# A change to a kernel

A Trainium2 kernel in raw Bass. Each change is traced through the code before it is run; then its result is given, and at the end why.

## The inputs

From the reference program:

~~~python
D_MODEL = 2048
BATCH = 1
SEQ = 256
DEPTH = 1
GRID_W = 64
CTX_LEN = 256
F32 = jnp.float32
HY_WIDTH = D_MODEL
HY_ORDER = 2
HY_SHORT = 3
HY_BANDS = 16
HY_EMB = 2 * HY_BANDS + 1
HY_FFN = 64
HY_MIN_DECAY = math.log(1e-2) / 1.5
HY_MAX_DECAY = math.log(1e-2) / 0.3
SSD_INNER = 2 * D_MODEL
SSD_HEAD_DIM = 64
SSD_HEADS = SSD_INNER // SSD_HEAD_DIM
SSD_STATE = 128
SSD_GROUPS = 8
SSD_HPG = SSD_HEADS // SSD_GROUPS
SSD_CONV = 3
SSD_CHUNK = 128
SSD_CONV_DIM = SSD_INNER + 2 * SSD_GROUPS * SSD_STATE
OFF_X = HY_ORDER * HY_WIDTH + HY_WIDTH
OFF_B = OFF_X + SSD_INNER
OFF_C = OFF_B + SSD_GROUPS * SSD_STATE
OFF_DT = OFF_C + SSD_GROUPS * SSD_STATE
OFF_Z = OFF_DT + 2 * SSD_HEADS
OFF_GATE = OFF_Z + SSD_INNER
N_COLS = OFF_GATE + 2 * D_MODEL
PEER_HEADS = 8
PEER_NKEYS = 128
PEER_EXPERTS = PEER_NKEYS * PEER_NKEYS
PEER_TOPK = 16
PEER_DKEY = 256
PEER_BLOCK = 128
DEEPNORM_ALPHA = (2.0 * DEPTH) ** 0.25
DEEPNORM_BETA = (8.0 * DEPTH) ** -0.25
~~~

The reference program's inputs, by name, type and shape:

~~~text
x: float32 [1, 256, 2048]
c: float32 [1, 2048]
ctx: float32 [1, 256, 2048]
c_ctx: float32 [2048]
ada_w: float32 [1, 2048, 12288]
ada_b: float32 [1, 12288]
w_in: float32 [1, 2048, 20608]
hy_conv_w: float32 [1, 3, 6144]
hy_conv_b: float32 [1, 6144]
hy_ffn_w1: float32 [1, 33, 64]
hy_ffn_b1: float32 [1, 64]
hy_freq1: float32 [1, 64]
hy_ffn_w2: float32 [1, 64, 64]
hy_ffn_b2: float32 [1, 64]
hy_freq2: float32 [1, 64]
hy_ffn_w3: float32 [1, 64, 4096]
hy_skip: float32 [1, 2, 2048]
ssd_conv_w: float32 [1, 3, 6144]
ssd_conv_b: float32 [1, 6144]
ssd_a_log: float32 [1, 2, 64]
ssd_dt_bias: float32 [1, 2, 64]
ssd_d: float32 [1, 2, 64]
ssd_norm_w: float32 [1, 4096]
w_branch_hy: float32 [1, 2048, 2048]
w_branch_ssd: float32 [1, 4096, 2048]
w_out: float32 [1, 2048, 2048]
ln1_g: float32 [1, 2048]
ln1_b: float32 [1, 2048]
peer_wq: float32 [1, 2048, 2048]
peer_subkeys: float32 [1, 8, 2, 128, 128]
peer_u: float32 [1, 16384, 2048]
peer_v: float32 [1, 16384, 2048]
ln2_g: float32 [1, 2048]
ln2_b: float32 [1, 2048]
~~~

## The kernel

This version passes the check below. Parts that the changes do not touch are left out, as marked.

~~~python
from contextlib import ExitStack
import numpy as np
import concourse.bass as bass
from concourse import mybir
ALU = mybir.AluOpType
ACT = mybir.ActivationFunctionType
AX = mybir.AxisListType.X
F32 = mybir.dt.float32
U32 = mybir.dt.uint32
P = 128
D = 2048
T = 256
TT = T // P
KT = D // P
# ... lines 15 to 21 left out
HALF = P // 2
CH = 512
NCHUNK = D // CH
ORDER = 2
PH, NKEY, TOPK = 8, 128, 16
ALPHA = 2.0 ** 0.25
# ... lines 28 to 38 left out
SQ_TILES = 16
# ... lines 40 to 45 left out
START_Q = START_OUT + N_OUT
# ... lines 47 to 53 left out
        self.sem, self.base, self.k, self.per, self.it = sem, 0, 0, 0, None
# ... lines 55 to 63 left out
    def inc(self, ins):
        ins.then_inc(self.sem, 1)
        self.k += 1
        return self.now()
# ... lines 68 to 80 left out
    for _ in range(2):
# ... lines 82 to 94 left out
        def sem(name):
            handle = ctx.enter_context(nc.semaphore(name))
            m.spent.append(handle.num)
            return handle
        ps = m.ps
# ... lines 100 to 102 left out
        stats = sb("stats", [P, 2 * TT, 4, 6])
        mv = sb("mv", [P, 2 * TT, 2])
# ... lines 105 to 128 left out
        first = sem("first_small_loaded")
# ... lines 130 to 153 left out
        st = sem("dve_step")
# ... lines 155 to 458 left out
def block_b(nc, m, d):
    with ExitStack() as ctx:
        def sb(name, shape, dt=F32):
            return ctx.enter_context(nc.sbuf_tensor(name, shape, dt))
        m.spent_by_b = []
        def sem(name):
            handle = ctx.enter_context(nc.semaphore(name))
            m.spent_by_b.append(handle.num)
            return handle
        ps = m.ps
# ... lines 469 to 496 left out
        wend, after, ones_t = (chain[:, T * n:T * n + T] for n in range(12, 15))
# ... lines 498 to 506 left out
        var = sb("var", [P, T])
        rstd = sb("rstd", [P, T])
        ntmp = sb("ntmp", [P, T])
# ... lines 510 to 543 left out
        var_v = sem("y_variance")
# ... lines 545 to 553 left out
        st = sem("b_dve_step")
        with nc.Block() as block:
# ... lines 556 to 702 left out
                    def deviation():
                        act.wait_ge(var_v, g + 1)
                        nc.scalar.activation(rstd[:], var[:], ACT.Sqrt).then_inc(sd_a, 1)
# ... lines 706 to 740 left out
            def _(v):
# ... lines 742 to 790 left out
                for dst, lo in ((cum, 0), (after, T)):
                    for t in range(TT):
                        at, src = dst[:, t * P:(t + 1) * P], du[:, lo + t * P:lo + (t + 1) * P]
# ... lines 794 to 927 left out
            def _(pe):
# ... lines 929 to 1045 left out
def gate_products(nc, pe, m, c, k, which, done=True):
# ... lines 1047 to 1087 left out
def block_c(nc, m, d):
    with ExitStack() as ctx:
        def sb(name, shape, dt=F32):
            return ctx.enter_context(nc.sbuf_tensor(name, shape, dt))
        def sem(name):
            return ctx.enter_context(nc.semaphore(name))
        ps = m.ps
# ... lines 1095 to 1127 left out
        out_v = sem("hyena_gated")
# ... lines 1129 to 1135 left out
        with nc.Block() as block:
            @block.sync
            def _(sp):
# ... lines 1139 to 1176 left out
            def _(pool):
# ... lines 1178 to 1187 left out
            def _(act):
# ... lines 1189 to 1220 left out
            def _(v):
# ... lines 1222 to 1256 left out
                def chunk(c, final):
# ... lines 1258 to 1306 left out
                    for t in range(TT):
# ... lines 1308 to 1311 left out
                        cols = slice(t * P, (t + 1) * P)
                        for g in range(2):
                            last = nc.vector.tensor_tensor(m.yhy[:, span(CT * c + 2 * g, 2), cols], half[:, g], u[:, g, 4:6, cols], ALU.mult)
# ... lines 1315 to 1322 left out
            def _(pe):
# ... lines 1324 to 1388 left out
        mm = nc.tensor.matmul(m.ps[:, bank, :], m.mT[:, k, t * P:(t + 1) * P], m.ring[:, slot, kk * CH:(kk + 1) * CH],
                              start=(k == 0), stop=(k == KT - 1))
    mm.then_inc(m.w_used, 1)
def block_d(nc, m, d):
    with ExitStack() as ctx:
        def sb(name, shape, dt=F32):
            return ctx.enter_context(nc.sbuf_tensor(name, shape, dt))
        def sem(name):
            return ctx.enter_context(nc.semaphore(name))
        ps = m.ps
# ... lines 1399 to 1410 left out
        gated = sem("outputs_gated")
# ... lines 1412 to 1414 left out
        TILES = (HALF_HY, HALF_SS)
        FIRST = [0, HALF_HY, HALF_HY + HALF_SS, 2 * HALF_HY + HALF_SS]
        PAIR = 2 * CH
# ... lines 1418 to 1432 left out
        with nc.Block() as block:
            @block.sync
            def _(sp):
# ... lines 1436 to 1441 left out
            def _(act):
# ... lines 1443 to 1459 left out
                def spread(n, src, s):
                    act.dma_start(m.u_rows[:, n, :].rearrange("p (o n) -> p o n", o=1),
                                  src.rearrange("(o a) n -> o (a n)", o=1).unsqueeze(0).to_broadcast([P, 1, D])).then_inc(s, 16)
# ... lines 1463 to 1479 left out
            def _(v):
# ... lines 1481 to 1501 left out
                def gates_at(p, t, c):
                    cols = p * PAIR + c * CH
# ... lines 1504 to 1537 left out
                done = 2
                for g in range(4):
# ... lines 1540 to 1549 left out
                    done = end + 1
# ... lines 1551 to 1554 left out
            def _(pe):
                def products(g, i, which=range(7), done=True):
                    ss = SUMS[g][1]
                    n = FIRST[g] + i
                    first, last = i == 0, i == TILES[ss] - 1
# ... lines 1560 to 1588 left out
                def turn(p, t, half, to_bank):
                    pe.wait_ge(gated, 12 * (p + 1))
                    for k in range(4):
                        cols = p * PAIR + (4 * half + k) * P
# ... lines 1593 to 1620 left out
def block_ef(nc, m, d):
    with ExitStack() as ctx:
        def sb(name, shape, dt=F32):
            return ctx.enter_context(nc.sbuf_tensor(name, shape, dt))
        def sem(name):
            return ctx.enter_context(nc.semaphore(name))
        ps = m.ps
        UNITS = TT * PH
        NB = 4
        HB = 2 * PH
        PAIRS_OF = PH * TOPK
        ROWS = UNITS * TOPK
        HALF_D = D // 2
        h2 = m.yhy[:].rearrange("p a b -> p (a b)").rearrange("p (t n) -> p t n", n=D)
        gate_rows = m.gates[:].rearrange("p a b -> p (a b)").rearrange("p (s n) -> p s n", n=D)
        u_slot = [m.u_rows[:, n, :] for n in range(SLOTS)] + [m.h[:, t, :] for t in range(TT)]
        NU = len(u_slot)
# ... lines 1638 to 1640 left out
        N_HOME = len(homes)
        turned_rows = sb("turned_rows", [P, 4, CH])
        tmp = turned_rows[:, 0:2, :]
        stats = sb("e_stats", [P, TT, 4, 6])
        mv = sb("e_mv", [P, TT, 2])
        var = sb("e_var", [P, TT])
        rstd = sb("e_rstd", [P, TT])
        ntmp = sb("e_ntmp", [P, TT])
# ... lines 1649 to 1655 left out
        keys = sb("keys", [P, HB, NKEY])
        scores = sb("scores", [P, UNITS * 2, NKEY])
        gate = sb("expert_gate", [P, ROWS])
        eidx = sb("expert_indices", [P, ROWS], U32)
        key_idx = sb("key_indices", [P, 2, ROWS])
        iota = sb("iota", [P, NKEY])
# ... lines 1662 to 1667 left out
        pos = sb("top_position", [P, TOPK], U32)
        bidxf = sb("best_index_f", [P, 2, TOPK])
        rank = sb("rank", [P, 2, TOPK], U32)
        rankf = sb("rank_f", [P, 2, TOPK])
        arg = sb("softmax_arg", [P, TOPK])
        ex = sb("softmax_exp", [P, TOPK])
        ssum = sb("softmax_sum", [P, 1])
        idle = sb("idle", [P, 16])
        dots = sb("dots", [P, 2, TOPK])
# ... lines 1677 to 1683 stand in the diff
            (m.u_rows[:].rearrange("p s n -> p (s n)"), m.mT[:].rearrange("p a b -> p (a b)")))]
        v_tile = m.yhy[:].rearrange("p a b -> p (a b)").rearrange("p (s n) -> p s n", n=HALF_D)
        NVT = 4
        scores_rows = scores[:].rearrange("p a b -> p (a b)")
# ... lines 1688 to 1697 stand in the diff
        st = sem("e_dve_step")
        mix_r = sem("mix_read")
        mix_v = sem("mix_gated")
        var_v = sem("e_variances")
# ... lines 1702 to 1719 left out
        home_in = [sem(f"query_weights_home_{n}_loaded") for n in range(N_HOME)]
        home_used = sem("query_weight_homes_used")
        idx_v = sem("indices_ready")
        u_in = [sem(f"u_row_{n}_gathered") for n in range(NU)]
        pool_step = sem("pool_steps")
        dot_v = sem("dots_by_dve")
        turn_p = sem("u_row_quarters_turned")
        turn_a = sem("u_row_quarters_copied")
        dot_p = sem("dots_by_pe")
        diag_v = sem("pe_dots_taken")
        gel_a = sem("gelu_done")
# ... lines 1731 to 1737 stand in the diff
        acc_v = sem("v_rows_added")
# ... lines 1739 to 1774 stand in the diff
        for c, u in ((2, 0), (3, 2)):
            at = [(u, 1), (u, 2), (u, 3), (u + 1, 0), (u + 1, 1), (u + 1, 2), (u + 1, 3), (u + 1, 3)]
            for where, piece in zip(at, later_pieces(c)):
                PIECES.setdefault(where, []).append(piece)
# ... lines 1779 to 1786 left out
        with nc.Block() as block:
            @block.sync
            def _(sp):
                for dst, src in ((sc2, d.mod_rows[2 * KT:3 * KT]), (sh2, d.mod_rows[KT:2 * KT])):
                    sp.dma_start(dst.rearrange("p (o n) -> p o n", o=1),
                                 src.rearrange("(o a) n -> o (a n)", o=1).unsqueeze(0).to_broadcast([P, 1, D])).then_inc(mods_in, 16)
                sp.dma_start(iota[:], d.iota).then_inc(small, 16)
                def store_h(t):
                    sp.wait_ge(h_fin, t + 1)
                    sp.dma_start(d.h_rows[:, t, :], m.h[:, t, :]).then_inc(h_st[t], 16)
                for n in range(RING + OUT_EARLY, N_OUT + SQ_TILES - N_HOME):
                    sp.wait_ge(m.w_used, START_OUT + n - RING + 1)
                    src = d.w_out[OUT_ORDER[n]] if n < N_OUT else d.w_q[n - N_OUT + (N_HOME if n >= N_OUT + 4 else 0)]
                    sp.dma_start(m.ring[:, n % RING, :], src).then_inc(m.w_full[n % RING], 16)
                    if n == 26:
                        store_h(0)
                    if n == N_OUT:
                        sp.dma_start(keys[:].rearrange("p a b -> p (a b)"), d.keys.rearrange("p a b c -> p (a b c)")).then_inc(keys_in, 16)
# ... lines 1805 to 1810 left out
                for i in range(NKEY):
                    if i == 0:
                        sp.wait_ge(dot_v, dve_rows(ROWS // 2 - 1))
                    if i == 2:
                        sp.wait_ge(dot_v, N_DVE)
                    if i >= NVT:
                        sp.wait_ge(vt_used, i - NVT + 1)
                    sp.dma_start(v_tile[:, i % NVT, :], d.v_dense[i]).then_inc(vt_in[i % NVT], 16)
# ... lines 1819 to 1825 stand in the diff
                pool.wait_ge(mods_in, 32)
# ... lines 1827 to 1829 left out
                nc.gpsimd.tensor_tensor(h2[:, 0, :], h2[:, 0, :], sc2, ALU.mult).then_inc(h2_p, 1)
# ... lines 1831 to 1837 stand in the diff
                        row_taken(pool, j - NU)
                    elif j >= SLOTS:
                        pool.wait_ge(h_st[j - SLOTS], 16)
                        pool.wait_ge(h2_v, j - SLOTS + 1)
# ... lines 1842 to 1856 stand in the diff
                def root(dst, src):
                    n = next(roots)
                    act.wait_ge(var_v, n)
                    nc.scalar.activation(dst, src, ACT.Sqrt).then_inc(sd_a, 1)
                def of_tile(t):
                    root(rstd[:, t:t + 1], var[:, t:t + 1])
                def of_queries(group):
                    cols = slice(2 * group[0], 2 * group[-1] + 2)
                    root(qr[:, cols], qvar[:, cols])
                def columns_of(t, quarters):
                    for n in quarters:
                        act.wait_ge(h2_pe, 4 * t + n + 1)
                        for k in range(4):
                            i = 4 * n + k
                            nc.scalar.activation(m.mT[:, i, T + t * P:T + (t + 1) * P], ps[:, 6 + n % 2, k * P:(k + 1) * P], ACT.Identity,
                                                 bias=m.modc[:, 3 * KT + i, 0:1], scale=m.modc[:, 4 * KT + i, 0:1]).then_inc(h2_a, 1)
                def copy_queries(c, t):
                    if t == 0:
                        act.wait_ge(q_mm, c + 1)
                    elif c == 1:
                        act.wait_ge(home_used, 4)
                    else:
                        act.wait_ge(m.w_used, START_Q + 4 * c + 4 - (N_HOME if c else 0))
# ... lines 1880 to 1888 left out
                def copy_scores(n):
                    c, t = PAIRS[n]
                    act.wait_ge(sc_pe, n + 1)
                    nc.scalar.copy(scores[:, HB * t + 4 * c:HB * t + 4 * c + 4, :],
                                   ps[:, SCORE_BANK if n else 3, :].rearrange("p (a b) -> p a b", b=NKEY)).then_inc(sc_a, 1)
                def exps():
# ... lines 1895 to 1901 stand in the diff
                def copy_quarter(k, g):
                    act.wait_ge(turn_p, 4 * k + g + 1)
                    if k:
                        act.wait_ge(dot_p, k)
                    nc.scalar.copy(turned_rows[:, g, :], ps[:, g % 2, :]).then_inc(turn_a, 1)
# ... lines 1907 to 1914 stand in the diff
                    tokens = ps[:, 4 + k % 4, :].rearrange("p (a i) -> p a i", i=NKEY)
                    for half in range(2):
                        of = slice(half * HALF, (half + 1) * HALF)
                        nc.scalar.copy(W[t][half][:, :, 4 * n:4 * n + 4].rearrange("p i a -> p a i"), tokens[:, :, of]).then_inc(w_a, 1)
# ... lines 1919 to 1934 left out
                for u in range(UNITS):
                    for h in range(NB):
                        k = NB * u + h
                        if h == 1 and u:
                            gelu(u - 1)
# ... lines 1940 to 1948 stand in the diff
                                copy_queries(c, 0)
# ... lines 1950 to 1952 left out
                        done, new = turns_at(u, h - 1) if h else turns_at(u - 1, NB - 1)
                        if done is not None:
                            copy_scores(done)
                        if new is not None:
                            copy_columns(new)
                        if (u, h) == (PH, 3):
# ... lines 1959 to 1980 stand in the diff
                turn = iter(range(1, 20))
                def deviation(var_, rstd_, ntmp_):
                    v.wait_ge(sd_a, next(turn))
                    n = c.inc(nc.vector.reciprocal(rstd_, rstd_))
                    v.wait_ge(st, n)
                    newton_rsqrt(nc, v, c, rstd_, var_, ntmp_)
                def of_tile(t):
                    one = slice(t, t + 1)
                    n = c.inc(nc.vector.bn_aggr(mv[:, t, :], stats[:, t]))
                    v.wait_ge(st, n)
                    nc.vector.tensor_scalar(var[:, one], mv[:, t, 1:2], 1e-6, None, ALU.add).then_inc(var_v, 1)
# ... lines 1992 to 1997 left out
                def mix(t, n):
                    cols = slice(n * CH, (n + 1) * CH)
                    v.wait_ge(m.w_used, START_OUT + (16 + 4 * n + 4 if t else OUT_EARLY + 2 * n + 2))
                    nc.vector.tensor_tensor(tmp[:, n % 2, :], gt1[:, cols], ps[:, 4 + (n % 2 if t else n), :], ALU.mult).then_inc(mix_r, 1)
                    v.wait_ge(mix_r, 4 * t + n + 1)
                    nc.vector.scalar_tensor_tensor(m.h[:, t, cols], m.h[:, t, cols], ALPHA, tmp[:, n % 2, :], ALU.mult, ALU.add).then_inc(mix_v, 1)
# ... lines 2004 to 2007 left out
                def normalise_twice(t):
                    of_tile(t)
                    row = m.h[:, t, :]
# ... lines 2011 to 2086 left out
                def weigh(unit):
# ... lines 2088 to 2092 left out
                    n = cs.inc(nc.vector.tensor_scalar(gate[:, TOPK * unit:TOPK * unit + TOPK], ex[:], ssum[:], None, ALU.mult))
                    v.wait_ge(sel, n)
                def coefficients(u):
                    of_unit = slice(TOPK * u, TOPK * u + TOPK)
                    v.wait_ge(gel_a, u + 1)
                    nc.vector.tensor_tensor(gate[:, of_unit], gate[:, of_unit], gel[:], ALU.mult).then_inc(co_v, 1)
                def dot_row(j):
                    u, t = j // TOPK, j // (ROWS // TT)
                    v.wait_ge(u_in[j % NU], 16 * (j // NU) + 16)
# ... lines 2102 to 2108 stand in the diff
                        v.wait_ge(diag_v, k)
# ... lines 2110 to 2126 stand in the diff
                    nc.vector.tensor_tensor(h2[:, 1, :], h2[:, 1, :], sc2, ALU.mult).then_inc(h2_p, 1)
# ... lines 2128 to 2182 stand in the diff
                    v.wait_ge(m.h_in[t], 16)
                    for n in range(4):
# ... lines 2185 to 2197 left out
                for u in range(UNITS):
                    if u in (1, 3, 5, 6):
# ... lines 2200 to 2210 stand in the diff
                            elif h == 1:
                                rank_pairs(u + 1)
                            elif h == 2:
                                weigh(u + 1)
                        if h == 1:
                            if u:
# ... lines 2217 to 2231 stand in the diff
                    for kq in range(2, 4):
                        project_out_tile(nc, pe, m, OUT_EARLY + 2 * n + kq - 2, 0, 4 + n, kq)
                def project_out(n):
                    pe.wait_ge(mix_r, n + 1 if n < 2 else n + 3)
                    for kq in range(4):
                        project_out_tile(nc, pe, m, SQ_TILES + 4 * n + kq, 1, 4 + n % 2, kq)
# ... lines 2238 to 2246 left out
                def project_q(c, kq, t):
# ... lines 2248 to 2265 left out
                    if t == TT - 1:
                        mm.then_inc(home_used if 0 <= n < N_HOME else m.w_used, 1)
# ... lines 2268 to 2277 left out
                def score(n):
# ... lines 2279 to 2282 left out
                    for j in range(4):
                        mm = nc.tensor.matmul(ps[:, SCORE_BANK if n else 3, j * NKEY:(j + 1) * NKEY], qT[:, j // 2, j % 2 * P:(j % 2 + 1) * P], keys[:, 4 * c + j, :], start=True, stop=True)
                    mm.then_inc(sc_pe, 1)
# ... lines 2286 to 2298 stand in the diff
                        mm = nc.tensor.matmul(ps[:, 2 + k % 2, 0:P], turned_rows[:, g, a * P:(a + 1) * P], m.mT[:, i, T + t * P:T + (t + 1) * P],
# ... lines 2300 to 2306 stand in the diff
                    if k >= 2:
                        pe.wait_ge(diag_v, k - 1)
                    else:
                        pe.wait_ge(sc_a, 1)
                    dot_quarter(k, 0)
                    turn_quarter(k, 2)
                    dot_quarter(k, 1)
                    turn_quarter(k, 3)
                    dot_quarter(k, 2)
                    dot_quarter(k, 3).then_inc(dot_p, 1)
                def turn_by_pair(t):
                    pe.wait_ge(co_v, PH * (t + 1))
                    if t:
                        pe.wait_ge(w_a, 2 * P // 4)
                    else:
                        pe.wait_ge(sc_a, len(PAIRS))
                        pe.wait_ge(q_a, 2 * NB)
                    of_tile = slice(t * PAIRS_OF, (t + 1) * PAIRS_OF)
                    for n, src in enumerate((gate[:, of_tile], key_idx[:, 0, of_tile], key_idx[:, 1, of_tile])):
                        mm = nc.tensor.transpose(ps[:, 4, n * P:(n + 1) * P], src, m.ident[:])
                    mm.then_inc(pair_p, 1)
                def spread_tokens(t, n):
                    k = n + t * P // 4
                    if n == 0:
# ... lines 2331 to 2341 stand in the diff
                    for t in range(TT):
                        for k in range(2):
                            mm = nc.tensor.matmul(ps[:, 2 * t + k, :], W[t][i // HALF][:, i % HALF, :], v_tile[:, i % NVT, k * CH:(k + 1) * CH],
                                                  start=(i == 0), stop=(i == NKEY - 1))
                            if i == NKEY - 1:
                                mm.then_inc(ffn_pe, 1)
                    if i < NKEY - 1:
                        mm.then_inc(vt_used, 1)
# ... lines 2350 to 2365 left out
                for piece in later_pieces(1):
                    project_q(*piece)
# ... lines 2368 to 2375 stand in the diff
                        if new is not None:
                            turn_queries(new)
                        for piece in PIECES.get((u, h), ()):
# ... lines 2379 to 2385 stand in the diff
                    spread_tokens(1, n)
                pe.wait_ge(w_a, 2 * TT * P // 4)
                pe.wait_ge(diag_v, N_PE)
                for i in range(NKEY):
# ... lines 2390 to 2401 left out
def build(nc, d):
    with ExitStack() as ctx:
        m = Args()
        def sb(name, shape, dt=F32):
            return ctx.enter_context(nc.sbuf_tensor(name, shape, dt))
        m.ps = ctx.enter_context(nc.psum_tensor("ps", [P, 8, 512], F32))
        m.ring = sb("ring", [P, RING, KT * P])
        m.w_full = [ctx.enter_context(nc.semaphore(f"ring_slot_{s}_full")) for s in range(RING)]
        m.w_used = ctx.enter_context(nc.semaphore("ring_tiles_used"))
# ... lines 2411 to 2416 left out
        with ExitStack() as opening:
            def early(name, shape):
                return opening.enter_context(nc.sbuf_tensor(name, shape, F32))
# ... lines 2420 to 2432 left out
        m.h = sb("h_rows", [P, TT, D])
        m.u_rows = sb("u_rows", [P, SLOTS, D])
        m.e_in = ctx.enter_context(nc.semaphore("e_rows_loaded"))
        m.h_in = [ctx.enter_context(nc.semaphore(f"x_rows_{t}_loaded")) for t in range(TT)]
# ... lines 2437 to 2439 left out
def shape_constants():
# ... lines 2441 to 2463 left out
    return {"dft_filter": filt, "dft_fwd": fwd, "dft_inv": inv, "feats": feats, "window": window,
            "iota": np.tile(np.arange(NKEY), (P, 1)), "sel2": np.arange(P)[:, None] % 32 == np.arange(2)[None]}
# ... lines 2466 to 2470 left out
def layouts(i):
# ... lines 2472 to 2490 left out
    keys = p["peer_subkeys"].transpose(3, 0, 1, 2)
    def cols(v):
# ... lines 2493 to 2538 left out
~~~

## The check

Each version is built for the chip and then run in the instruction-level simulator with its race detector on. The run must end, and the outputs must be finite and agree with the reference within bounds. A version can fail by a data race, a semaphore race, a deadlock, NaN or inf, wrong values, a read of memory that it has not written, or a refusal by the build. The simulator fills memory that was never written with NaN and refuses most reads of bytes that still belong to an earlier tile.

## Change 1, to the kernel above

~~~diff
--- before.py
+++ after.py
@@ -1677,7 +1677,7 @@
         gel = sb("gelu", [P, TOPK])
         junk = sb("masked_products", [P, P])
         by_pair = sb("by_pair", [P, 3, P])
-        one_hot = keys
+        one_hot = keys[:].rearrange("p (s r a) b -> p s r a b", s=2, r=2)
         ring_rows = m.ring[:].rearrange("p s n -> p (s n)")
         W = [[a.rearrange("p (i t) -> p i t", t=P) for a in pieces] for pieces in (
             (gate_rows.rearrange("p s n -> p (s n)"), ring_rows),
@@ -1688,10 +1688,11 @@
         h_flat = m.h[:].rearrange("p a b -> p (a b)")
         v_slot = [a[:, n * HALF_D:(n + 1) * HALF_D] for a in (scores_rows, h_flat) for n in range(4)]
         NV = len(v_slot)
-        V_LATE = ROWS - 24
         acc = turned_rows[:].rearrange("p a b -> p (a b)").rearrange("p (t n) -> p t n", n=HALF_D)
-        gt2 = keys[:].rearrange("p a b -> p (a b)")
-        lng2, lnb2 = scores_rows[:, 0:D], scores_rows[:, D:2 * D]
+        gt2 = gate_rows[:, 0, :]
+        gated = keys[:].rearrange("p (r a) b -> p r (a b)", r=4)
+        lng2, lnb2 = gate_rows[:, 1, :], gate_rows[:, 2, :]
+        h_last = m.u_rows[:, 0:TT, :]
         mods_in = sem("e_scale_shift_rows_loaded")
         small = sem("f_small_loaded")
         keys_in = sem("keys_loaded")
@@ -1731,7 +1732,9 @@
         co_v = sem("coefficients_ready")
         pair_p = sem("by_pair_turned")
         pair_a = sem("by_pair_copied")
-        hot_v = sem("one_hots_ready")
+        hot_v = sem("one_hots_by_dve")
+        hot_p = sem("distances_or_scaled_one_hots_by_pool")
+        hot_a = sem("one_hots_by_act")
         spread_p = sem("tokens_spread")
         w_a = sem("expert_weights_copied")
         v_in = [sem(f"v_row_{n}_gathered") for n in range(NV)]
@@ -1739,36 +1742,40 @@
         vt_in = [sem(f"v_tile_{n}_loaded") for n in range(NVT)]
         vt_used = sem("v_tiles_done")
         ffn_pe = sem("ffn_summed")
-        gt2_in = sem("last_gate_row_loaded")
-        ln2_in = sem("last_norm_rows_loaded")
-        h_in = sem("h_rows_reloaded")
+        last_in = sem("last_rows_loaded")
         out_v = sem("out_ready")
         out_st = sem("out_stored")
         PAIRS = [(0, 0), (1, 0), (0, 1), (1, 1), (2, 0), (2, 1), (3, 0), (3, 1)]
         GROUPS_AT = {0: [1, 2, 3], 2: [4, 5], 4: [6, 7]}
         TURN_BANK, SCORE_BANK = 6, 7
-        N_PE = UNITS * NB - 1
-        def on_pe(j):
-            return j % 4 == 3 and j // 4 < N_PE
+        BY_PE = (2, 5, 8, 11, 14)
+        PE_ROWS = [j for j in range(ROWS) if j % TOPK in BY_PE]
+        N_PE = len(PE_ROWS)
+        def pe_rows(j):
+            return sum(i <= j for i in PE_ROWS)
         def dve_rows(j):
-            return j + 1 - min((j + 1) // 4, N_PE)
+            return j + 1 - pe_rows(j)
         N_DVE = dve_rows(ROWS - 1)
+        def pe_rows_at(s):
+            return [k for k, j in enumerate(PE_ROWS) if j // 4 == s]
         def row_taken(engine, j):
-            if on_pe(j):
-                engine.wait_ge(turn_p, 4 * (j // 4) + 4)
+            if j in PE_ROWS:
+                engine.wait_ge(turn_p, 4 * pe_rows(j))
             else:
                 engine.wait_ge(dot_v, dve_rows(j))
-        def v_at(k):
-            return k % NV if k < V_LATE else (k - V_LATE) % 4
-        def v_before(k):
-            before = [i for i in range(k) if v_at(i) == v_at(k)]
-            return before[-1] + 1 if before else 0, 16 * (len(before) + 1)
+        V_LAST = 8
+        EARLY_AT = {ROWS - 21: (0, 0), ROWS - 18: (0, 1), ROWS - 15: (1, 0), ROWS - 12: (1, 1)}
         def v_pair(k):
-            return PAIRS_OF * (k % TT) + k // TT
-        FIRST_SPREAD, LAST_SPREAD = (9, 0), (12, 3)
-        def spread_at(u, h):
-            k = 4 * (u - FIRST_SPREAD[0]) + h
-            return range(2 * k, 2 * k + 2) if FIRST_SPREAD <= (u, h) <= LAST_SPREAD else ()
+            m = k - (ROWS - 2 * V_LAST)
+            if m < 0:
+                return PAIRS_OF * (k % TT) + k // TT
+            return PAIRS_OF * (m // V_LAST) + PAIRS_OF - V_LAST + m % V_LAST
+        FIRST_SPREAD, DOUBLE = NB * PH + 3, (40, 44, 48)
+        def spread_at(s):
+            if not FIRST_SPREAD <= s < NB * UNITS:
+                return range(0)
+            first = s - FIRST_SPREAD + sum(d < s for d in DOUBLE)
+            return range(first, first + (2 if s in DOUBLE else 1))
         def later_pieces(c):
             return [(c, kq, t) for kq in range(4) for t in range(TT)]
         PIECES = {}
@@ -1819,7 +1826,7 @@
                 for k in range(2 * TT):
                     sp.wait_ge(out_v, k + 1)
                     t, part = k // 2, slice(k % 2 * HALF_D, (k % 2 + 1) * HALF_D)
-                    sp.dma_start(d.out[t * P:(t + 1) * P, part], m.h[:, t, part]).then_inc(out_st, 16)
+                    sp.dma_start(d.out[t * P:(t + 1) * P, part], h_last[:, t, part]).then_inc(out_st, 16)
                 sp.wait_ge(out_st, 16 * 2 * TT)
             @block.gpsimd
             def _(pool):
@@ -1831,7 +1838,27 @@
                 pool.wait_ge(h2_p, 2)
                 nc.gpsimd.tensor_tensor(h2[:, 0, :], h2[:, 0, :], sh2, ALU.add).then_inc(h2_p, 1)
                 pool.wait_ge(h_fin, TT)
+                def squared_distances(n):
+                    pool.wait_ge(pair_a, 1)
+                    if n >= 2:
+                        pool.wait_ge(spread_p, n - 1)
+                    far = one_hot[:, n % 2, 1]
+                    nc.gpsimd.tensor_tensor(far, iota[:].unsqueeze(1).to_broadcast([P, 4, NKEY]),
+                                            by_pair[:, 2, 4 * n:4 * n + 4].unsqueeze(2).to_broadcast([P, 4, NKEY]), ALU.subtract).then_inc(hot_p, 1)
+                    pool.wait_ge(hot_p, 2 * n + 1)
+                    nc.gpsimd.tensor_tensor(far, far, far, ALU.mult).then_inc(hot_p, 1)
+                def scale_one_hots(n):
+                    k = n + P // 4
+                    pool.wait_ge(hot_v, P // 4 + 2 * n + 1)
+                    nc.gpsimd.tensor_tensor(one_hot[:, k % 2, 0], one_hot[:, k % 2, 0],
+                                            by_pair[:, 0, 4 * n:4 * n + 4].unsqueeze(2).to_broadcast([P, 4, NKEY]), ALU.mult).then_inc(hot_p, 1)
+                hots_before = {}
+                for s in range(FIRST_SPREAD, NB * UNITS):
+                    for i, n in enumerate(spread_at(s)):
+                        hots_before.setdefault(4 * s + 4 + 2 * i, []).append(n)
                 for j in range(ROWS):
+                    for n in hots_before.get(j, ()):
+                        squared_distances(n)
                     if j % TOPK == 0:
                         pool.wait_ge(idx_v, j // TOPK + 1)
                     if j >= NU:
@@ -1842,15 +1869,20 @@
                     pool.sem_inc(pool_step, 1)
                     nc.gpsimd.indirect_dma_start(
                         u_slot[j % NU], None, d.peer_u, bass.IndirectOffsetOnAxis(ap=eidx[:, j:j + 1], axis=0)).then_inc(u_in[j % NU], 16)
+                for n in hots_before.get(ROWS, ()):
+                    squared_distances(n)
                 for k in range(ROWS):
                     if k == 4:
                         pool.wait_ge(dot_v, N_DVE)
                         pool.wait_ge(turn_p, 4 * N_PE)
-                    if k >= 8:
-                        pool.wait_ge(acc_v, v_before(k)[0])
+                    if k == NV:
+                        for n in range(P // 4):
+                            scale_one_hots(n)
+                    if k >= NV:
+                        pool.wait_ge(acc_v, k - NV + 1)
                     pool.sem_inc(pool_step, 1)
                     nc.gpsimd.indirect_dma_start(
-                        v_slot[v_at(k)], None, d.v_rest, bass.IndirectOffsetOnAxis(ap=eidx[:, v_pair(k):v_pair(k) + 1], axis=0)).then_inc(v_in[v_at(k)], 16)
+                        v_slot[k % NV], None, d.v_rest, bass.IndirectOffsetOnAxis(ap=eidx[:, v_pair(k):v_pair(k) + 1], axis=0)).then_inc(v_in[k % NV], 16)
             @block.scalar
             def _(act):
                 roots = iter(range(1, 20))
@@ -1895,7 +1927,7 @@
                     nc.scalar.activation(ex[:], arg[:], ACT.Exp).then_inc(ex_a, 1)
                 def gelu(u):
                     act.wait_ge(dot_v, dve_rows(TOPK * u + TOPK - 1))
-                    act.wait_ge(diag_v, min(NB * u + NB, N_PE))
+                    act.wait_ge(diag_v, pe_rows(TOPK * u + TOPK - 1))
                     if u:
                         act.wait_ge(co_v, u)
                     nc.scalar.activation(gel[:], dots[:, u % 2, :], ACT.Gelu_apprx_tanh).then_inc(gel_a, 1)
@@ -1907,8 +1939,19 @@
                 def copy_by_pair(t):
                     act.wait_ge(pair_p, t + 1)
                     if t:
-                        act.wait_ge(hot_v, P)
+                        act.wait_ge(hot_v, P // 4)
+                        act.wait_ge(hot_p, 2 * P // 4)
+                        act.wait_ge(hot_a, 5 * P // 4)
                     nc.scalar.copy(by_pair[:].rearrange("p a b -> p (a b)"), ps[:, 4, 0:3 * P]).then_inc(pair_a, 1)
+                def finish_one_hots(n):
+                    act.wait_ge(hot_p, 2 * n + 2)
+                    near = one_hot[:, n % 2, 1]
+                    nc.scalar.activation(near, near, ACT.Relu, bias=1.0, scale=-1.0).then_inc(hot_a, 1)
+                    act.wait_ge(hot_v, n + 1)
+                    for a in range(4):
+                        token = 4 * n + a
+                        nc.scalar.activation(one_hot[:, n % 2, 0, a, :], one_hot[:, n % 2, 0, a, :], ACT.Copy,
+                                             scale=by_pair[:, 0, token:token + 1]).then_inc(hot_a, 1)
                 def copy_weights(t, n):
                     k = n + t * P // 4
                     act.wait_ge(spread_p, k + 1)
@@ -1940,9 +1983,9 @@
                         if h == 2 and u < UNITS - 1:
                             act.wait_ge(arg_v, u + 2)
                             exps()
-                        if k < N_PE:
+                        for row in pe_rows_at(k):
                             for g in range(4):
-                                copy_quarter(k, g)
+                                copy_quarter(row, g)
                         if u in GROUPS_AT:
                             c = PAIRS[GROUPS_AT[u][-1]][0]
                             if h == 0:
@@ -1959,22 +2002,26 @@
                             copy_by_pair(0)
                             act.wait_ge(m.w_used, START_Q + SQ_TILES - N_HOME)
                             act.wait_ge(home_used, N_HOME)
-                        for n in spread_at(u, h):
+                        for n in spread_at(k):
+                            finish_one_hots(n)
+                        for n in spread_at(k - 1):
                             copy_weights(0, n)
+                for n in spread_at(NB * UNITS - 1):
+                    copy_weights(0, n)
                 gelu(UNITS - 1)
                 copy_by_pair(1)
                 for n in range(P // 4):
                     copy_weights(1, n)
-                def spread(dst, src, s):
+                def spread(dst, src):
                     act.dma_start(dst.rearrange("p (o n) -> p o n", o=1),
-                                  src.rearrange("(o a) n -> o (a n)", o=1).unsqueeze(0).to_broadcast([P, 1, D])).then_inc(s, 16)
-                spread(gt2, d.mod_rows[3 * KT:4 * KT], gt2_in)
-                act.wait_ge(acc_v, V_LATE)
-                act.dma_start(m.h[:], d.h_rows).then_inc(h_in, 16)
-                act.wait_ge(acc_v, ROWS)
-                spread(lng2, d.ln[2], ln2_in)
-                spread(lnb2, d.ln[3], ln2_in)
-                root(rstd[:], var[:])
+                                  src.rearrange("(o a) n -> o (a n)", o=1).unsqueeze(0).to_broadcast([P, 1, D])).then_inc(last_in, 16)
+                act.wait_ge(vt_used, HALF)
+                act.dma_start(h_last, d.h_rows).then_inc(last_in, 16)
+                spread(gt2, d.mod_rows[3 * KT:4 * KT])
+                spread(lng2, d.ln[2])
+                spread(lnb2, d.ln[3])
+                for t in range(TT):
+                    root(rstd[:, t:t + 1], var[:, t:t + 1])
             @block.vector
             def _(v):
                 c, cs = Count(st), Count(sel)
@@ -2102,7 +2149,7 @@
                     nc.vector.tensor_tensor_reduce(out=u_slot[j % NU], in0=u_slot[j % NU], in1=h2[:, t, :], scale=1.0, scalar=0.0,
                                                    op0=ALU.mult, op1=ALU.add, accum_out=dots[:, u % 2, j % TOPK:j % TOPK + 1]).then_inc(dot_v, 1)
                 def take_diagonal(k):
-                    j = 4 * k + 3
+                    j = PE_ROWS[k]
                     n = j % TOPK
                     v.wait_ge(dot_p, k + 1)
                     if k:
@@ -2110,17 +2157,13 @@
                     nc.vector.tensor_tensor_reduce(out=junk[:], in0=ps[:, 2 + k % 2, 0:P], in1=m.ident[:], scale=1.0, scalar=0.0,
                                                    op0=ALU.mult, op1=ALU.add, accum_out=dots[:, j // TOPK % 2, n:n + 1]).then_inc(diag_v, 1)
                 def one_hots(t, n):
+                    k = n + t * P // 4
                     v.wait_ge(pair_a, t + 1)
-                    done = n + t * P // 4
-                    if done >= 2:
-                        v.wait_ge(spread_p, done - 1)
-                    for a in range(4):
-                        token = 4 * n + a
-                        s = 2 * (token % 8)
-                        nc.vector.tensor_scalar(one_hot[:, s, :], iota[:], by_pair[:, 1, token:token + 1], by_pair[:, 0, token:token + 1],
-                                                ALU.is_equal, ALU.mult)
-                        nc.vector.tensor_scalar(one_hot[:, s + 1, :], iota[:], by_pair[:, 2, token:token + 1], None,
-                                                ALU.is_equal).then_inc(hot_v, 1)
+                    if k >= 2:
+                        v.wait_ge(spread_p, k - 1)
+                    for r in range(1 + t):
+                        nc.vector.tensor_tensor(one_hot[:, k % 2, r], iota[:].unsqueeze(1).to_broadcast([P, 4, NKEY]),
+                                                by_pair[:, 1 + r, 4 * n:4 * n + 4].unsqueeze(2).to_broadcast([P, 4, NKEY]), ALU.is_equal).then_inc(hot_v, 1)
                 def modulate_rows():
                     v.wait_ge(h2_pe, 8)
                     v.wait_ge(h2_p, 3)
@@ -2128,55 +2171,46 @@
                     v.wait_ge(h2_p, 4)
                     nc.vector.tensor_tensor(h2[:, 1, :], h2[:, 1, :], sh2, ALU.add).then_inc(h2_p, 1)
                 def add_row(k):
-                    t, first = k % TT, k < TT
-                    _, landed = v_before(k)
+                    t = v_pair(k) // PAIRS_OF
                     coefficient = gate[:, v_pair(k):v_pair(k) + 1]
-                    v.wait_ge(v_in[v_at(k)], landed)
-                    if first:
-                        nc.vector.tensor_scalar(acc[:, t, :], v_slot[v_at(k)], coefficient, None, ALU.mult).then_inc(acc_v, 1)
+                    v.wait_ge(v_in[k % NV], 16 * (k // NV) + 16)
+                    if k < TT:
+                        nc.vector.tensor_scalar(acc[:, t, :], v_slot[k % NV], coefficient, None, ALU.mult).then_inc(acc_v, 1)
                     else:
-                        v.wait_ge(acc_v, k - 1)
-                        nc.vector.scalar_tensor_tensor(acc[:, t, :], v_slot[v_at(k)], coefficient, acc[:, t, :],
+                        v.wait_ge(acc_v, k - 1 if k <= ROWS - 2 * V_LAST else k)
+                        nc.vector.scalar_tensor_tensor(acc[:, t, :], v_slot[k % NV], coefficient, acc[:, t, :],
                                                        ALU.mult, ALU.add).then_inc(acc_v, 1)
-                def finish_late_columns():
-                    v.wait_ge(acc_v, ROWS)
-                    v.wait_ge(gt2_in, 16)
-                    v.wait_ge(h_in, 16)
-                    for t in range(TT):
-                        n = c.inc(nc.vector.tensor_tensor(acc[:, t, :], acc[:, t, :], gt2[:, HALF_D:D], ALU.mult))
+                def finish_early_columns(t, k):
+                    cols = slice(k * CH, (k + 1) * CH)
+                    v.wait_ge(last_in, 64)
+                    v.wait_ge(ffn_pe, 2 * t + k + 1)
+                    n = c.inc(nc.vector.tensor_tensor(gated[:, 2 * t + k, :], gt2[:, cols], ps[:, 2 * t + k, :], ALU.mult))
                     v.wait_ge(st, n)
-                    for t in range(TT):
-                        n = c.inc(nc.vector.scalar_tensor_tensor(m.h[:, t, HALF_D:D], m.h[:, t, HALF_D:D], ALPHA, acc[:, t, :], ALU.mult, ALU.add))
+                    n = c.inc(nc.vector.scalar_tensor_tensor(h_last[:, t, cols], h_last[:, t, cols], ALPHA, gated[:, 2 * t + k, :], ALU.mult, ALU.add))
                     v.wait_ge(st, n)
-                    for t in range(TT):
-                        for k in range(2, 4):
-                            n = c.inc(nc.vector.bn_stats(stats[:, t, k, :], m.h[:, t, k * CH:(k + 1) * CH]))
+                    c.inc(nc.vector.bn_stats(stats[:, t, k, :], h_last[:, t, cols]))
+                def finish_late_columns(t):
+                    v.wait_ge(acc_v, ROWS if t else ROWS - V_LAST)
+                    n = c.inc(nc.vector.tensor_tensor(acc[:, t, :], acc[:, t, :], gt2[:, HALF_D:D], ALU.mult))
                     v.wait_ge(st, n)
-                def finish_early_columns():
-                    for t in range(TT):
-                        for k in range(2):
-                            cols = slice(k * CH, (k + 1) * CH)
-                            v.wait_ge(ffn_pe, 2 * t + k + 1)
-                            n = c.inc(nc.vector.tensor_tensor(acc[:, t, cols], gt2[:, cols], ps[:, 2 * t + k, :], ALU.mult))
-                            v.wait_ge(st, n)
-                            n = c.inc(nc.vector.scalar_tensor_tensor(m.h[:, t, cols], m.h[:, t, cols], ALPHA, acc[:, t, cols], ALU.mult, ALU.add))
-                            v.wait_ge(st, n)
-                            n = c.inc(nc.vector.bn_stats(stats[:, t, k, :], m.h[:, t, cols]))
+                    n = c.inc(nc.vector.scalar_tensor_tensor(h_last[:, t, HALF_D:D], h_last[:, t, HALF_D:D], ALPHA, acc[:, t, :], ALU.mult, ALU.add))
                     v.wait_ge(st, n)
-                    for t in range(TT):
-                        n = c.inc(nc.vector.bn_aggr(mv[:, t, :], stats[:, t]))
+                    for k in range(2, 4):
+                        n = c.inc(nc.vector.bn_stats(stats[:, t, k, :], h_last[:, t, k * CH:(k + 1) * CH]))
                     v.wait_ge(st, n)
-                    nc.vector.tensor_scalar(var[:], mv[:, :, 1], 1e-6, None, ALU.add).then_inc(var_v, 1)
-                    v.wait_ge(ln2_in, 32)
-                    for t in range(TT):
-                        n = c.inc(nc.vector.scalar_tensor_tensor(m.h[:, t, :], m.h[:, t, :], mv[:, t, 0:1], lng2, ALU.subtract, ALU.mult))
-                    deviation(var[:], rstd[:], ntmp[:])
+                    n = c.inc(nc.vector.bn_aggr(mv[:, t, :], stats[:, t]))
+                    v.wait_ge(st, n)
+                    nc.vector.tensor_scalar(var[:, t:t + 1], mv[:, t, 1:2], 1e-6, None, ALU.add).then_inc(var_v, 1)
+                def last_norm(t):
+                    one = slice(t, t + 1)
+                    n = c.inc(nc.vector.scalar_tensor_tensor(h_last[:, t, :], h_last[:, t, :], mv[:, t, 0:1], lng2, ALU.subtract, ALU.mult))
+                    deviation(var[:, one], rstd[:, one], ntmp[:, one])
                     v.wait_ge(st, c.now())
-                    for t in range(TT):
-                        for k in range(2):
-                            cols = slice(k * HALF_D, (k + 1) * HALF_D)
-                            nc.vector.scalar_tensor_tensor(m.h[:, t, cols], m.h[:, t, cols], rstd[:, t:t + 1], lnb2[:, cols],
-                                                           ALU.mult, ALU.add).then_inc(out_v, 1)
+                def last_store(t):
+                    for k in range(2):
+                        cols = slice(k * HALF_D, (k + 1) * HALF_D)
+                        nc.vector.scalar_tensor_tensor(h_last[:, t, cols], h_last[:, t, cols], rstd[:, t:t + 1], lnb2[:, cols],
+                                                       ALU.mult, ALU.add).then_inc(out_v, 1)
                 nc.vector.tensor_scalar(m.modc[:, 4 * KT:5 * KT, 0], m.modc[:, 4 * KT:5 * KT, 0], 1.0, None, ALU.add).then_inc(col_v, 1)
                 v.wait_ge(m.e_in, 32)
                 for t in range(TT):
@@ -2200,11 +2234,11 @@
                         v.wait_ge(sc_a, {1: 2, 3: 5, 5: 7, 6: 8}[u])
                     for h in range(NB):
                         k = NB * u + h
-                        for n in range(4):
-                            if not on_pe(4 * k + n):
-                                dot_row(4 * k + n)
-                        if k:
-                            take_diagonal(k - 1)
+                        for j in range(4 * k, 4 * k + 4):
+                            if j not in PE_ROWS:
+                                dot_row(j)
+                            if j - 4 in PE_ROWS:
+                                take_diagonal(pe_rows(j - 5))
                         if u < UNITS - 1:
                             if h == 0:
                                 rank_halves(u + 1)
@@ -2217,15 +2251,25 @@
                                 coefficients(u - 1)
                             if u in GROUPS_AT:
                                 normalise_queries(GROUPS_AT[u])
-                        for n in spread_at(u, h):
+                        for n in spread_at(k + 1):
                             one_hots(0, n)
+                take_diagonal(N_PE - 1)
                 coefficients(UNITS - 1)
                 for n in range(P // 4):
                     one_hots(1, n)
                 for k in range(ROWS):
                     add_row(k)
-                finish_late_columns()
-                finish_early_columns()
+                    if k in EARLY_AT:
+                        finish_early_columns(*EARLY_AT[k])
+                    if k == ROWS - V_LAST - 1:
+                        finish_late_columns(0)
+                    if k == ROWS - V_LAST + 1:
+                        last_norm(0)
+                    if k == ROWS - V_LAST + 3:
+                        last_store(0)
+                finish_late_columns(1)
+                last_norm(1)
+                last_store(1)
             @block.tensor
             def _(pe):
                 def project_out_late(n):
@@ -2286,13 +2330,13 @@
                 def turn_quarter(k, g):
                     if 4 * k + g >= 2:
                         pe.wait_ge(turn_a, 4 * k + g - 1)
-                    row = u_slot[(4 * k + 3) % NU]
+                    row = u_slot[PE_ROWS[k] % NU]
                     for a in range(4):
                         i = 4 * g + a
                         mm = nc.tensor.transpose(ps[:, g % 2, a * P:(a + 1) * P], row[:, i * P:(i + 1) * P], m.ident[:])
                     mm.then_inc(turn_p, 1)
                 def dot_quarter(k, g):
-                    t = k // (NB * PH)
+                    t = PE_ROWS[k] // (ROWS // TT)
                     pe.wait_ge(turn_a, 4 * k + g + 1)
                     for a in range(4):
                         i = 4 * g + a
@@ -2300,7 +2344,7 @@
                                               start=(i == 0), stop=(i == KT - 1))
                     return mm
                 def row_by_pe(k):
-                    j = 4 * k + 3
+                    j = PE_ROWS[k]
                     pe.wait_ge(u_in[j % NU], 16 * (j // NU) + 16)
                     turn_quarter(k, 0)
                     turn_quarter(k, 1)
@@ -2331,11 +2375,13 @@
                         pe.wait_ge(pair_a, t + 1)
                     if k >= 4:
                         pe.wait_ge(w_a, 2 * (k - 3))
+                    if t:
+                        pe.wait_ge(hot_p, 2 * P // 4 + n + 1)
+                        pe.wait_ge(hot_v, P // 4 + 2 * n + 2)
+                    else:
+                        pe.wait_ge(hot_a, 5 * n + 5)
                     for a in range(4):
-                        token = 4 * n + a
-                        s = 2 * (token % 8)
-                        pe.wait_ge(hot_v, P * t + token + 1)
-                        mm = nc.tensor.matmul(ps[:, 4 + k % 4, a * NKEY:(a + 1) * NKEY], one_hot[:, s, :], one_hot[:, s + 1, :], start=True, stop=True)
+                        mm = nc.tensor.matmul(ps[:, 4 + k % 4, a * NKEY:(a + 1) * NKEY], one_hot[:, k % 2, 0, a, :], one_hot[:, k % 2, 1, a, :], start=True, stop=True)
                     mm.then_inc(spread_p, 1)
                 def sum_tile(i):
                     pe.wait_ge(vt_in[i % NVT], 16 * (i // NVT) + 16)
@@ -2368,8 +2414,8 @@
                 for u in range(UNITS):
                     for h in range(NB):
                         k = NB * u + h
-                        if k < N_PE:
-                            row_by_pe(k)
+                        for row in pe_rows_at(k):
+                            row_by_pe(row)
                         done, new = turns_at(u, h)
                         if done is not None:
                             score(done)
@@ -2379,7 +2425,7 @@
                             project_q(*piece)
                         if (u, h) == (PH, 2):
                             turn_by_pair(0)
-                        for n in spread_at(u, h):
+                        for n in spread_at(k):
                             spread_tokens(0, n)
                 turn_by_pair(1)
                 for n in range(P // 4):
~~~

### Trace

1. Hunks in order.
- `one_hot` becomes a 5-D view of `keys` (s=2, r=2, a=4, 128). `gt2`, `lng2`, `lnb2` move to `gate_rows` 0 to 2, `gated` goes onto `keys`, and `h_last` onto `u_rows` slots 0 and 1. `V_LATE` goes.
- `hot_p` and `hot_a` are added, and `last_in` replaces three semaphores.
- PE rows become `BY_PE = (2, 5, 8, 11, 14)` of each unit. `EARLY_AT` is new, and `row_taken`, `v_pair` and `spread_at(s)` with `FIRST_SPREAD = NB * PH + 3` are changed.
- Output store reads `h_last`.
- Pool gains `squared_distances` and `scale_one_hots`, and V slots become `k % NV`.
- Act: `gelu` count, `copy_by_pair` waits, `finish_one_hots`, `copy_quarter` per row index, the tail's loads.
- Vector: `take_diagonal`, `one_hots`, `add_row`, the split final norm, and the loop that calls them.
- PE: `turn_quarter`, `dot_quarter`, `row_by_pe`, `spread_tokens` waits, the loop.

2. Constants. UNITS = 16, NB = 4, PH = 8, TOPK = 16, ROWS = 256. `N_PE` = 16 × 5 = 80 and N_DVE = 176. FIRST_SPREAD = 35. Spread steps 35 to 63 are 29 steps, plus three doubles (40, 44, 48), giving 32 = P // 4 groups. `spread_at(40)` is first = 5, range(5, 7); `spread_at(41)` is first = 6 + 1 = 7; `spread_at(63)` is 28 + 3 = 31. No group is skipped or repeated.

3. `PE_ROWS` per step: step 0 has row 2 (index 0), step 1 has row 5 (index 1), step 2 rows 8 and 11 (2, 3), step 3 row 14 (4). Vector takes row j-4 at row j, with `take_diagonal(pe_rows(j - 5))`. At j = 6, pe_rows(1) = 0; at j = 9, pe_rows(4) = 1; at j = 255, row 251 is index 78. Row 254 is index 79, taken after the loop by `take_diagonal(N_PE - 1)`. The indices agree.

4. Do the early steps run? `row_by_pe(k)` turns quarters 0 and 1, then for k >= 2 does `pe.wait_ge(diag_v, k - 1)`. At index 2 (row 8) it needs diag_v 1, given at Vector j = 6, step 1. At index 3 (row 11) it needs 2, given at j = 9. At index 4 (row 14) it needs 3, from row 8, taken at j = 12, which is in step 3 itself. So for the last row of each unit PE now depends on Vector having entered the same step. In step 3 nothing printed stops Vector at the end of step 2 on an Act action of step 3: `weigh` belongs with the `exps()` that Act issues at h == 2 ahead of its quarter copies. No printed cycle there. The bodies of `weigh` and the ranks are partly left out.

5. Is `keys` free when the one-hots start? `turn_by_pair(0)` waits `sc_a` at len(PAIRS), hence all score matmuls are done; `pair_a` 1 follows from `pair_p` 1. Both `squared_distances` and `one_hots` wait for `pair_a`, so the old readers are closed by that wait.

6. Who supplies `pair_a` 1, and what does Vector do while it is missing? Vector issues one-hots with `for n in spread_at(k + 1)`. At k = 34 (u = 8, h = 2) that is `spread_at(35)` = range(0, 1), so `one_hots(0, 0)` runs at the end of step 34 and starts with `v.wait_ge(pair_a, 1)`. The only increment of `pair_a` is in `copy_by_pair`, and the first call is on Act under `if (u, h) == (PH, 3)`, that is k = 35.

7. What stands before that call on Act in step 35? `for row in pe_rows_at(k): for g in range(4): copy_quarter(row, g)`. Step 35 covers rows 140 to 143; 142 % 16 = 14, so row 142 is in `PE_ROWS`. Its index is 8 × 5 + 4 = 44 (130, 133, 136, 139, 142 are 40 to 44). `copy_quarter(44, g)` waits `turn_p` >= 177 + g, so g = 2 needs 179.

8. Can PE reach turn_p 179? `row_by_pe(44)` emits `turn_quarter(44, 0)` and `(44, 1)`, bringing `turn_p` to 178. Next is `pe.wait_ge(diag_v, 43)`; only after it come `dot_quarter(44, 0)` and `turn_quarter(44, 2)`. So 179 needs diag_v 43.

9. Where does diag_v reach 43? It needs `take_diagonal(42)`, row 136, at Vector j = 140: pe_rows(135) = 42. Rows 140 to 143 are step 35. By the end of step 34 Vector has run j = 136 to 139; of rows 132 to 135 only 133 is a PE row, index 41, giving diag_v 42. Vector's program in step 34 then ends in `one_hots(0, 0)`, whose wait stands ahead of j = 140.

10. The cycle: Vector waits for `pair_a` 1 (Act, step 35, behind `copy_quarter(44, 2)`); Act waits for `turn_p` 179 (PE, behind the diag_v wait); PE waits for diag_v 43 (Vector, step 35, behind the `pair_a` wait). Each wait sits in its own engine's in-order stream. Could another instruction raise one of the three? `pair_a` is raised only by `copy_by_pair`, `turn_p` only by `turn_quarter`, `diag_v` only by `take_diagonal`. None lies on a free path. Is the two-quarter lookahead enough? No, Act needs all four quarters before its next statement.

11. Is something ahead of it able to relieve the cycle, such as `turn_by_pair(0)`? It is issued by PE at (8, 2), k = 34, waits `co_v` 8 from `coefficients(7)` at Vector step 33, and completes; `pair_p` 1 is ready but Act does not get to it. In the version before, step 35's PE row was index 35 and needed diag_v 34, taken by Vector in step 34, while one-hots began only at (9, 0); that spacing avoided the cycle.

12. Pool: `hots_before` puts `squared_distances(0)` before j = 144, with `pair_a` 1 awaited too. Rows 140 to 143 have been issued before that, so Pool is a further victim and not the cause.

13. Remaining places. `scale_one_hots(n)` waits `hot_v` 32 + 2n + 1, matching two increments per group in tile 1. `spread_tokens` waits `hot_p` 64 + n + 1 and `hot_v` 32 + 2n + 2, consistent. `add_row` waits `acc_v` k in the same-tile tail. In tile 0 `hot_a` is 1 + 4 per group, 160 in all, as `5 * P // 4`. New elementwise Pool operands are all in SBUF. `Relu` with `bias=1.0` is an immediate; the Trainium skill allows scale and bias as immediates or pointers. The tail is not reached.

14. Weighing: the cycle of step 10 is fixed by program order and exact counts, so it holds on every schedule. No earlier race or refusal shows in the printed lines. The forecast is that the run stops at step 35 with Vector, Act and PE waiting on each other.

Verdict before the run: it deadlocks (chance of passing: 3 in 100).

### Result

The version deadlocked.

~~~text
DeadlockException: Deadlock detected!
simulate(): machine quiescent with 10 timeline(s) still parked — deadlock:
  Core 0: DVE waits for ACT, ACT waits for PE, PE waits for DVE.
  The program has branches, so an instruction said to be still to come may never run.
  Core 0: DVE is stuck at I-13150 (TensorTensor, kernel.py:2165): by_pair_copied (Sem120) is 0 and must be >= 1. ACT I-11021 (TensorCopy, kernel.py:1945) would add 1, but comes 4 instructions after I-11015, where ACT is stuck; 1 more instruction would add to it.
  Core 0: ACT is stuck at I-11015 (EventSemaphore, just before kernel.py:1938): u_row_quarters_turned (Sem127) is 178 and must be >= 179. PE I-17182 (Matmult, kernel.py:2336) would add 1, but comes 8 instructions after I-17173, where PE is stuck; 141 more instructions would add to it.
  Core 0: PE is stuck at I-17173 (EventSemaphore, just before kernel.py:2343): pe_dots_taken (Sem124) is 42 and must be >= 43. DVE I-20058 (ISA, kernel.py:2157) would add 1, but comes 5 instructions after I-13150, where DVE is stuck; 37 more instructions would add to it.
  Core 0: SP is stuck at I-7256 (DMACopy, kernel.py:1825): dots_by_dve (Sem128) is
~~~

## Trying a fix

Steps 6 to 10 of the trace found this fault. DVE parks on `by_pair_copied` 1, ACT on `u_row_quarters_turned` 179, PE on `pe_dots_taken` 43. A repair must let `copy_by_pair(0)` run before the quarter copies of step 35; its input is turned in PE's step 34.

~~~diff
--- before.py
+++ after.py
@@ -1984,4 +1984,6 @@
                             act.wait_ge(arg_v, u + 2)
                             exps()
+                        if (u, h) == (PH, 3):
+                            copy_by_pair(0)
                         for row in pe_rows_at(k):
                             for g in range(4):
@@ -2000,5 +2002,4 @@
                             copy_columns(new)
                         if (u, h) == (PH, 3):
-                            copy_by_pair(0)
                             act.wait_ge(m.w_used, START_Q + SQ_TILES - N_HOME)
                             act.wait_ge(home_used, N_HOME)
~~~

Act now raises `pair_a` after its step 34 alone, and `pair_p` 1 comes from PE's step 34, so Vector reaches j = 140 and gives diag_v 43. The waits guarding `W` stay before the first weight copy. The double groups at steps 40, 44 and 48 need only PE's preceding step. The risk is a fault in the never reached one-hots of tile 1 or in the split final norm; their counts agree on paper. Chance of passing: 77 in 100.

The patched version passed the check.

The run confirms that the cycle is gone and that the one-hots of both tiles and the split final norm pass; it was not run on a chip. The patch cures the fault and keeps the whole change; only Act's step-35 quarter copies now follow `copy_by_pair(0)`. "need only PE's preceding step" is too narrow: that step's spread also waits for `hot_a`, behind Pool's `hot_p`. "A repair must let `copy_by_pair(0)` run before the quarter copies" is too strong: issuing `one_hots` for `spread_at(k)` on Vector would also cut this cycle (not run).

## Why change 1 failed

The deciding rule comes from the code and message: each engine runs its stream in order, so an increment behind a wait that is never met never comes. Before the change the one-hots began only at (9, 0), a step after the first `copy_by_pair`. The Trainium skill's page "Debugging Trainium Hangs" lists unsatisfiable semaphore waits as a cause of hangs, so a chip would hang too (not run).

The trace in hindsight. Steps 6 to 10 decided it and hold.

One slip, in step 14: "the run stops at step 35 with Vector, Act and PE". Act and PE stop in step 35, but Vector stops at the end of step 34, as step 6 itself says.

Step 12's "Rows 140 to 143 have been issued before that" rests on the left-out slot count; the message confirms only that PE already had row 142. Step 4's doubt about left-out bodies of `weigh` and the ranks is settled for the steps up to 34, since the engines got there. Step 13's tail checks were not reached by the failing run; the patched version ran the tail and passed.

To carry over. When work is moved to an earlier step or rows are repacked among engines, write each engine's program order for the first step that uses the new work. Check that every increment it waits for does not stand behind another engine's wait that needs, directly or through further engines, a later instruction of the waiting engine.
